# A change to a kernel

A Trainium2 kernel in Tile for eight cores. Each change is traced through the code before it is run; then its result is given, and at the end why.

## The inputs

From the reference program:

~~~python
D_MODEL = 1024
BATCH = 1
SEQ = 512
DEPTH = 1
CHUNK = 64
Q_BLOCK = 128
HEAD_DIM = 64
ROT_DIM = HEAD_DIM // 4
ROPE_THETA = 500000.0
RMS_EPS = 1e-6
A_HEADS = 4
A_QK_DIM = HEAD_DIM
A_V_DIM = 2 * HEAD_DIM
A_WIDTH = A_HEADS * A_V_DIM
B_HEADS = 8
B_QK_DIM = HEAD_DIM
B_LATENT = 128
B_OUT_DIM = HEAD_DIM
B_WIDTH = B_HEADS * B_OUT_DIM
IDX_HEADS = 8
IDX_DIM = 64
IDX_TOPK_MAX = 256
MIX_WIDTH = A_WIDTH + B_WIDTH
IN_SIZES = (A_HEADS * A_QK_DIM, A_HEADS * A_QK_DIM, A_HEADS * A_QK_DIM, A_HEADS * A_QK_DIM,
            A_HEADS * A_V_DIM,
            B_HEADS * B_QK_DIM, B_QK_DIM, B_LATENT, IDX_HEADS * IDX_DIM, IDX_DIM, IDX_HEADS)
N_IN = sum(IN_SIZES)
N_EXPERTS = 32
TOP_K = 4
D_FF = D_MODEL
SWIGLU_LIMIT = 7.0
SWIGLU_ALPHA = 1.702
EXPERT_BLOCK = 256
kernel_name = "hybrid_diffattn_dsa_moe_block"
_drawn_inputs = setup_float32
def setup_float32(seed: int = 0) -> dict:
    key = jax.random.key(0)
    ks = jax.random.split(key, 24)
    def nrm(k, shape, scale):
        return jax.random.normal(k, shape, jnp.float32) * scale
    D = D_MODEL
    return {
        "x": nrm(ks[0], (BATCH, SEQ, D), 1.0),
        "c": nrm(ks[1], (BATCH, D), 1.0),
        "norm1_g": 1.0 + nrm(ks[2], (DEPTH, D), 0.02),
        "norm2_g": 1.0 + nrm(ks[3], (DEPTH, D), 0.02),
        "w_ada": nrm(ks[4], (DEPTH, D, 6 * D), D ** -0.5),
        "b_ada": nrm(ks[5], (DEPTH, 6 * D), 0.02),
        "w_in": nrm(ks[6], (DEPTH, D, N_IN), D ** -0.5),
        "w_out": nrm(ks[7], (DEPTH, MIX_WIDTH, D), MIX_WIDTH ** -0.5),
        "a_q_norm_g": 1.0 + nrm(ks[8], (DEPTH, A_QK_DIM), 0.02),
        "a_k_norm_g": 1.0 + nrm(ks[9], (DEPTH, A_QK_DIM), 0.02),
        "a_lambda": nrm(ks[10], (DEPTH, 4, A_QK_DIM), 0.1),
        "a_sub_g": 1.0 + nrm(ks[11], (DEPTH, A_V_DIM), 0.02),
        "b_q_norm_g": 1.0 + nrm(ks[12], (DEPTH, B_QK_DIM), 0.02),
        "b_k_norm_g": 1.0 + nrm(ks[13], (DEPTH, B_QK_DIM), 0.02),
        "b_kv_norm_g": 1.0 + nrm(ks[14], (DEPTH, B_LATENT), 0.02),
        "b_w_uv": nrm(ks[15], (DEPTH, B_HEADS, B_LATENT, B_OUT_DIM), B_LATENT ** -0.5),
        "router_w": nrm(ks[16], (DEPTH, D, N_EXPERTS), D ** -0.5),
        "router_b": nrm(ks[17], (DEPTH, N_EXPERTS), 0.01),
        "w_gate": nrm(ks[18], (DEPTH, N_EXPERTS, D, D_FF), D ** -0.5),
        "b_gate": nrm(ks[19], (DEPTH, N_EXPERTS, D_FF), 0.01),
        "w_up": nrm(ks[20], (DEPTH, N_EXPERTS, D, D_FF), D ** -0.5),
        "b_up": nrm(ks[21], (DEPTH, N_EXPERTS, D_FF), 0.01),
        "w_down": nrm(ks[22], (DEPTH, N_EXPERTS, D_FF, D), D_FF ** -0.5),
        "b_down": nrm(ks[23], (DEPTH, N_EXPERTS, D), 0.01),
    }
def setup_float32(seed=0):
    import zlib
    import numpy as np
    out = dict(_drawn_inputs(seed))
    spreads = {}
    factors = {'a_q_norm_g': 5.706,
     'a_k_norm_g': 6.586,
     'b_q_norm_g': 8.0,
     'b_k_norm_g': 8.0,
     'b_kv_norm_g': 4.006,
     'router_b': 3.878,
     'b_gate': 28.45,
     'b_up': 35.23,
     'b_down': 31.874,
     'norm2_g': 2.901,
     'a_sub_g': 6.411}
    for name, (base, spread) in spreads.items():
        noise = np.random.default_rng([zlib.crc32(name.encode()), seed]).standard_normal(out[name].shape)
        drawn = base * np.exp(spread * noise) if base else spread * noise
        out[name] = __import__('jax').numpy.asarray(drawn.astype(out[name].dtype))
    for name, factor in factors.items():
        out[name] = (out[name] * factor).astype(out[name].dtype)
    return out
def setup_inputs():
    return {k: jnp.asarray(v).astype(jnp.bfloat16) for k, v in setup_float32(0).items()}
~~~

## The kernel

This version passes the check below. Parts that the changes do not touch are left out, as marked.

~~~python
import math
import numpy as np
import ml_dtypes
import concourse.bass as bass
import concourse.tile as tile
from concourse import mybir
BF = mybir.dt.bfloat16
F16 = mybir.dt.float16
F32 = mybir.dt.float32
I32 = mybir.dt.int32
AF = mybir.ActivationFunctionType
OP = mybir.AluOpType
AX = mybir.AxisListType
GROUPS = [list(range(8))]
EPS = 1e-6
NEG = -1.0e9
def input_shard_spec():
    s8 = ("core_a", "core_b", "hbm")
    return {
        "x": (None, s8, None),
        "w_ada": (None, None, s8),
        "b_ada": (None, s8),
# ... lines 23 to 47 left out
        for kb in range(4):
# ... lines 49 to 75 left out
def kernel(tc, ins, outs):
# ... lines 77 to 85 left out
    V, S, T, P, Y = nc.vector, nc.scalar, nc.tensor, nc.gpsimd, nc.sync
    mm = T.matmul
    def bc(ap, n):
        return ap.unsqueeze(2).to_broadcast([ap.shape[0], ap.shape[1], n])
    def bm(ap, n):
        return ap.unsqueeze(1).to_broadcast([ap.shape[0], n, ap.shape[1]])
    def allgather(dst, src, pattern, stream=None):
        with tc.collective(replica_groups=GROUPS, shared_outs=[dst], sems=1, stream=stream) as cc:
            (r,) = cc.sems
            cc.remote_dma_broadcast_einops(dst, src, remote_sem=r, repeat=pattern)
            trig = cc.last_trigger
            cc.wait_inc(r, 16, acquire=[dst])
        return trig
    def alltoall(dst, src, pattern, stream=None):
        with tc.collective(replica_groups=GROUPS, shared_outs=[dst], sems=1, stream=stream) as cc:
            (r,) = cc.sems
            cc.remote_dma_broadcast_einops(dst, src, remote_sem=r, rearrange=pattern)
            cc.wait_inc(r, 16, acquire=[dst])
    ENG = mybir.EngineType
    SYNC = mybir.DependencyInfo(mybir.DependencyClass.Sync, mybir.DependencyReason.DATA)
    def after(load, other):
        tc.add_manual_dep(load.ins, other.ins.name, SYNC, reason="the send goes first")
    RING = 12
    with tc.sbuf_pool(name="cst", bufs=1) as cp, tc.sbuf_pool(name="ring", bufs=RING) as rp, \
            tc.psum_pool(name="ps", bufs=8) as pp, tc.sbuf_pool(name="late", bufs=1) as pl:
        def bank(dt=F32, n=512):
            return pp.tile([128, n], dt, name="bank", tag="bank")
        def view(ps, n):
            return ps[:, 0:64 * n].rearrange("p (c t) -> p c t", t=64)
        def unit():
            return rp.tile([128, 8, 512], BF, name="u", tag="u")
        pid = Y.partition_id()
        pc = cp.tile([128, 314], F32, name="pc")
        mrow = cp.tile([1, 512], BF, name="mrow")
        c16 = cp.tile([128, 256], F16, name="c16")
        cbf = cp.tile([128, 640], BF, name="cbf")
        id16, rot16 = c16[:, 0:128], c16[:, 128:256]
        idb, blkb, upb, repb = cbf[:, 0:128], cbf[:, 128:256], cbf[:, 256:384], (cbf[:, 384:512], cbf[:, 512:640])
        ctab, stab, mcol, sel, idf = pc[:, 0:64], pc[:, 64:128], pc[:, 128:132], pc[:, 132:136], pc[:, 136:264]
        anti, want = pc[0:49, 264:313], pc[0:1, 313:314]
        onesb = cp.tile([128, 128], BF, name="onesb")
        epst = cp.tile([128, 1], F32, name="epst")
        modall = cp.tile([128, 8, 6], F32, name="modall")
        ebias = cp.tile([128, 96], F32, name="ebias")
        x1T = cp.tile([128, 8, 64], F32, name="x1T")
        md = modall[:].rearrange("p r f -> p (r f)")
        hall = cp.tile([128, 8, 8, 64], BF, name="hall")
        gall = cp.tile([32, 8, 64], BF, name="gall")
        selg = cp.tile([32, 4], BF, name="selg")
        h2 = pl.tile([128, 8, 64], F32, name="h2")
        h2h = pl.tile([128, 8, 64], F16, name="h2h")
        h2l = pl.tile([128, 8, 64], F16, name="h2l")
        h2b = pl.tile([128, 8, 64], BF, name="h2b")
        lgs = pl.tile([64, 4, 32], F32, name="lgs")
        v8r = pl.tile([64, 8], F32, name="v8r")
        nm = pl.tile([64, 4], F32, name="nm")
        cni = cp.tile([1, 8], I32, name="cni")
        cnx = cp.tile([1, 1], I32, name="cnx")
        gown = pl.tile([32, 64], BF, name="gown")
        rows2 = pl.tile([96, 128], BF, name="rows2")
        rotf = cp.tile([128, 128], F32, name="rotf")
        rw = pl.tile([128, 8, 32], BF, name="rw")
        rb = pl.tile([1, 32], BF, name="rb")
        dum = pl.tile([128, 1], F32, name="dum")
        dall = pl.tile([128, 8, 1], F32, name="dall")
        def rsq(dst, src, inv_n, tmp):
            S.activation(tmp, src, AF.Ln, bias=epst[:src.shape[0], :], scale=inv_n)
            S.activation(dst, tmp, AF.Exp, scale=-0.5)
# ... lines 154 to 158 left out
        def ghalf(e, hf):
            order.append(("g", e, hf))
            order.append(("u", e, hf))
# ... lines 162 to 167 left out
        def load_unit(dep=None, part=(0, 8)):
            kind, e, hf = key = order[0]
            if part[0] == 0:
                units[key] = unit()
            if part[1] == 8:
                order.pop(0)
            a_, b_ = part
            src = {"g": wgv, "u": wuvv, "d": wdv}[kind]
            i = Y.dma_start(out=units[key][:, a_:b_], in_=src[e, :, a_:b_, 512 * hf:512 * hf + 512])
            if dep is not None:
                after(i, dep)
        wrk = {ENG.PE, ENG.Activation, ENG.DVE, ENG.SP}
        with tc.manual_schedule(engines=wrk), tc.sbuf_pool(name="pa", bufs=1) as pa, tc.sbuf_pool(name="pw", bufs=1) as pw:
            xt = pa.tile([64, 1024], BF, name="xt")
            rowc = pa.tile([8, 128], BF, name="rowc")
            rows1 = pa.tile([22, 128], BF, name="rows1")
            rows3 = pa.tile([6, 128], BF, name="rows3")
            wuv = pa.tile([128, 8, 64], BF, name="wuv")
            lamv = pa.tile([128, 256], BF, name="lamv")
            def rowsof(ap, n):
                return ap.rearrange("o (r q) -> (o r) q", q=n)
            S.preload_act_table_set("natural_log_exp_and_others")
# ... lines 190 to 192 left out
            zrow = pa.tile([1, 256], BF, name="zrow")
# ... lines 194 to 198 left out
            def adav(k):
                u = ada[0 if k < 4 else 1][:].rearrange("p a b -> p (a b)")
                return u[:, (k % 4) * 768:(k % 4) * 768 + 768]
            def ldada(g_):
                Y.dma_start(out=ada[g_][:].rearrange("p a b -> p (a b)")[:, 0:3072].rearrange("p (k n) -> p k n", n=768),
                            in_=wav[:, 4 * g_:4 * g_ + 4, :])
# ... lines 205 to 217 left out
            wv_ = ins["w_in"][0].rearrange("(k p) n -> p k n", p=128)
            def ld(dst, lo, hi, dep=None):
                i = Y.dma_start(out=dst, in_=wv_[:, :, lo:hi])
                if dep is not None:
                    after(i, dep)
# ... lines 223 to 226 left out
            def warm(n, dep=None, cols=512):
                ps = bank()
                for i in range(n):
                    w_ = mm(ps[:, 0:cols], lhsT=idb, rhs=cbf[:, 0:cols], start=True, stop=True)
                    if dep is not None and i == 0:
                        after(w_, dep)
            tp = bank(BF)
            T.transpose(tp[:, 0:8], rowc[:], idb[0:8, 0:8])
            csl = pa.tile([128, 8], F32, name="csl")
            sl = pa.tile([128, 8], F32, name="sl")
            sl2 = pa.tile([128, 8], F32, name="sl2")
            shl = pa.tile([128, 8, 2], F16, name="shl")
# ... lines 239 to 248 left out
            xr = pa.tile([64, 1024], F32, name="xr")
            ssx = pa.tile([64, 1], F32, name="ssx")
            rx = pa.tile([64, 4], F32, name="rx")
# ... lines 252 to 265 left out
            cols = cp.tile([128, 28], F32, name="cols")
# ... lines 267 to 270 left out
            mown = pa.tile([128, 6], F32, name="mown")
# ... lines 272 to 288 left out
            gq = pa.tile([128, 4], F32, name="gq")
            V.tensor_scalar(gq[:], cols[:, 22:26], 0.125, None, OP.mult)
            gsub = pa.tile([128, 1], F32, name="gsub")
# ... lines 292 to 294 left out
            idf2 = pa.tile([128, 64], F32, name="idf2")
            V.tensor_tensor(idf2[:], repb[0][:, 0:64], repb[1][:, 0:64], OP.add)
            ikp = pa.tile([128, 2, 64], F16, name="ikp")
            qih = pa.tile([128, 4, 128], F16, name="qih")
            qil = pa.tile([128, 4, 128], F16, name="qil")
            qbd = pa.tile([128, 8, 128], F16, name="qbd")
            qbl = pa.tile([128, 8, 128], F16, name="qbl")
# ... lines 302 to 305 left out
            blkf = pa.tile([128, 128], F32, name="blkf")
            V.tensor_copy(blkf[:], blkb)
            onesf = pa.tile([128, 1], F32, name="onesf")
            V.memset(onesf[:], 1.0)
            ikall = pa.tile([128, 2, 8, 64], F16, name="ikall")
            kall = pa.tile([128, 10, 8, 64], F16, name="kall")
            vall = pa.tile([128, 5, 8, 64], F16, name="vall")
            kp = pa.tile([128, 10, 64], F16, name="kp")
            vp = pa.tile([128, 5, 64], F16, name="vp")
            g1c = pa.tile([128, 8], F32, name="g1c")
            V.scalar_tensor_tensor(g1c[:], md[:, 8:16], 1.0, n1g, OP.add, OP.mult)
            hT = [pa.tile([128, 4, 64], F32, name="hT%d" % i) for i in range(2)]
            hhi = [pa.tile([128, 4, 64], F16, name="hhi%d" % i) for i in range(2)]
            hlo = [pa.tile([128, 4, 64], F16, name="hlo%d" % i) for i in range(2)]
# ... lines 320 to 326 left out
            V.tensor_tensor(hlo[1][:], hT[1][:], hhi[1][:], OP.subtract)
            def proj(dst, w, col, m, hs):
                n = len(hs) * 8
                i = 0
                for h in hs:
                    for k in range(8):
                        mm(dst, lhsT=w[:, k, col:col + m], rhs=h[k // 4][:, k % 4, :], start=(i == 0), stop=(i == n - 1))
                        i += 1
            def ropemm(raw, nch):
                rp_ = bank()
                mm(rp_[:, 0:nch * 64], lhsT=rotf[:], rhs=raw, start=True, stop=True)
                return view(rp_, nch)
            def sbuf(ps, nch, eng=None):
                raw = pw.tile([128, nch, 64], F32, name="raw%d" % nch)
                S.copy(raw[:], view(ps, nch))
                return raw[:]
            def sumsq(ps, nch, ones, dt=F32):
                sq = pw.tile([128, 5 if dt == F32 else 8, 64], dt, name="sq%d" % (dt == F32), tag="sq%d" % (dt == F32))
                S.activation(sq[:, 0:nch], ps, AF.Square)
                ss = bank()
                mm(ss[:, 0:nch * 64], lhsT=ones, rhs=sq[:, 0:nch], start=True, stop=True)
                return view(ss, nch)
            def rstd(ssv, nch, inv_n):
                ln = pw.tile([128, 5, 64], F32, name="ln")
                rs = pw.tile([128, 5, 64], F32, name="rs")
                rsq(rs[:, 0:nch], ssv, inv_n, ln[:, 0:nch])
                return rs
# ... lines 354 to 359 left out
            i1 = pa.tile([128, 64], F32, name="i1")
            i2 = pa.tile([128, 64], F32, name="i2")
# ... lines 362 to 367 left out
            cf = front.__enter__()
            def share(i, dst, src, pattern):
                cf.remote_dma_broadcast_einops(dst, src, remote_sem=cf.sems[i], repeat=pattern)
                trig = cf.last_trigger
                cf.wait_inc(cf.sems[i], 16, acquire=[dst])
                return trig
            share(0, ikall[:], ikp[:], "R p a t -> S p a R t")
# ... lines 375 to 400 left out
            t1 = pw.tile([128, 5, 64], F32, name="t1")
            t2 = pw.tile([128, 5, 64], F32, name="t2")
# ... lines 403 to 409 left out
            wsel = pa.tile([128, 4], F32, name="wsel")
# ... lines 411 to 414 left out
            wdg = pa.tile([128, 4, 64], F32, name="wdg")
# ... lines 416 to 418 left out
            rels = {}
            def halves(ap, h):
                return ap.rearrange("p (r h t) -> p r h t", h=2, t=32)[:, :, h, :]
            def sc_qk(j):
                ps = bank()
                for i, (a, b) in enumerate(((qih, 0), (qih, 1), (qil, 0))):
                    mm(ps[:], lhsT=a[:, j, :], rhs=ikall[:, b], start=(i == 0), stop=(i == 2))
                rels[j] = pw.tile([128, 512], F32, name="rel%d" % j, tag="rel%d" % j)
                S.activation(rels[j][:], ps[:], AF.Relu)
            def sc_w(j):
                for h in range(2):
                    mm(sph[64 * h:64 * h + 64, :], lhsT=wdg[:, j, :], rhs=halves(rels[j][:], h), start=False, stop=(j == 3))
            mm(sph, lhsT=onesb[0:1, :], rhs=halves(mrow[:], 0), start=True, stop=False)
            sqk = pw.tile([128, 512], F32, name="sqk", tag="rel3")[:, 0:320].rearrange("p (c t) -> p c t", t=64)
# ... lines 433 to 441 left out
            kn = pw.tile([128, 5, 64], F32, name="kn")
# ... lines 443 to 449 left out
            t1 = pw.tile([128, 5, 64], F32, name="t1")
            t2 = pw.tile([128, 5, 64], F32, name="t2")
# ... lines 452 to 460 left out
            sc0 = pa.tile([128, 256], F32, name="sc0")
            S.copy(sc0[:], sph)
            ROUNDS = 11
            wka = pa.tile([128, 256], F32, name="wka")
            wkb = pa.tile([128, 256], F32, name="wkb")
            selb = pa.tile([128, 256], BF, name="selb")
            lst = pa.tile([128, 8 * ROUNDS], F32, name="lst")
            lts = pa.tile([49, 128], F32, name="lts")
            mgd = pa.tile([128, 49], F32, name="mgd")
            thr = pa.tile([128, 1], F32, name="thr")
            cnt = pa.tile([128, 1], F32, name="cnt")
            bad = pa.tile([1, 1], I32, name="bad")
            fulla, fullb = xr[:, 0:512], xr[:, 512:1024]
            def topk():
                cur = sph
                for r in range(ROUNDS):
                    v8 = lst[:, 8 * r:8 * r + 8]
                    yield V.max(v8, cur)
                    nxt = wka if r % 2 == 0 else wkb
                    if r < ROUNDS - 1:
                        yield V.match_replace(nxt[:], v8, cur, -3.0e38)
                    cur = nxt[:]
            def topk_end1():
                lt = bank()
                T.transpose(lt[0:49, 0:128], lst[:, 39:88], idf)
                V.tensor_copy(lts[:, 0:64], lt[0:49, 64:128])
                V.tensor_copy(lts[:, 64:128], lt[0:49, 0:64])
            def topk_end1b():
                rv = bank()
                mm(rv[:, 0:49], lhsT=lts[:], rhs=anti, start=True, stop=True)
                V.tensor_tensor(mgd[:], rv[:, 0:49], lst[:, 39:88], OP.min)
                V.tensor_reduce(thr[:], mgd[:], AX.X, OP.max)
                V.tensor_scalar(thr[:], thr[:], 0.5 * NEG, None, OP.max)
                V.tensor_scalar(wka[:], sc0[:], thr[:, 0:1], 0.0, OP.is_ge, OP.add, accum_out=cnt[:])
            def topk_end2():
                tot = bank()
                mm(tot[0:1, 0:1], lhsT=cnt[:], rhs=onesf[:], start=True, stop=True)
                V.tensor_scalar(selb[:], sc0[:], thr[:, 0:1], NEG, OP.is_lt, OP.mult)
                V.tensor_scalar(bad[:], tot[0:1, 0:1], want, None, OP.not_equal)
# ... lines 500 to 519 left out
            def step(n):
                for _ in range(n):
                    i = next(tk, None)
                    if i is not None:
                        last[0] = i
            def qproj(u, cs, ps):
                for c in cs:
                    proj(view(ps, 4)[:, c, :], u, 128 * c, 128, both)
            def qfin1(gi, psq, rs):
                kn = pw.tile([128, 512], F32, name="qkn%d" % (gi // 2), tag="rel%d" % (gi // 2))[:, 0:256].rearrange("p (c t) -> p c t", t=64)
                V.scalar_tensor_tensor(kn, psq, gq[:, gi:gi + 1], rs[:, 0:4], OP.mult, OP.mult)
                t1 = pw.tile([128, 512], F32, name="qt%d" % (gi // 2), tag="rel%d" % (2 + gi // 2))[:, 0:256].rearrange("p (c t) -> p c t", t=64)
                P.tensor_tensor(t1, kn, bm(ctab, 4), OP.mult)
                return t1, ropemm(kn, 4)
            def qfin2(half, t1, rpv):
                t2 = pw.tile([128, 4, 64], F32, name="qu%d" % half, tag="qu")
                V.tensor_tensor(t2[:], rpv, bm(stab, 4), OP.mult)
                P.tensor_tensor(t1, t1, t2[:], OP.add)
                for hf in range(2):
                    pr, cr = slice(64 * hf, 64 * hf + 64), slice(64 * hf, 64 * hf + 64)
                    S.copy(qbd[pr, 4 * half:4 * half + 4, cr], t1[pr])
                    P.tensor_tensor(qbl[pr, 4 * half:4 * half + 4, cr], t1[pr], qbd[pr, 4 * half:4 * half + 4, cr], OP.subtract)
# ... lines 542 to 568 left out
            lp = pa.tile([128, 2, 64], F32, name="lp")
            l2 = pa.tile([128, 2], F32, name="l2")
            neglam = pa.tile([128, 1], F32, name="neglam")
            lv = lamv[:].rearrange("p (a b d) -> p a b d", a=2, b=2)
            wuvs = pa.tile([128, 512], F16, name="wuvs")
# ... lines 574 to 580 left out
            vtok = pa.tile([128, 4, 512], F16, name="vtok")
            vb = pa.tile([128, 4, 512], F16, name="vb")
            g2c = pa.tile([128, 8], F32, name="g2c")
            P.tensor_scalar(g2c[:], md[:, 32:40], 1.0, None, OP.add)
            P.tensor_tensor(g2c[:], g2c[:], n2g, OP.mult)
            lgc = pa.tile([64, 32], F32, name="lgc")
            rc2 = pa.tile([64, 2], F32, name="rc2")
            shf = pa.tile([128, 8], F16, name="shf")
            shr = pa.tile([128, 8], F32, name="shr")
            shb = pa.tile([128, 2, 8, 64], F16, name="shb")
# ... lines 591 to 594 left out
            mx = pa.tile([128, 8], F32, name="mx")
            sm = pa.tile([128, 8], F32, name="sm")
            rc = pa.tile([128, 8], F32, name="rc")
            dg = pa.tile([128, 8, 128], F16, name="dg")
            pj = {}
            def vtokens(kb):
                tp = bank(F16, 512)
                for c in range(4):
                    T.transpose(tp[:, 128 * c:128 * c + 128], vall[:, c, 2 * kb:2 * kb + 2, :], id16)
                S.copy(vtok[:, kb, :], tp[:, 0:512])
            def vlat(kb):
                ps = bank()
                mm(ps[:], lhsT=vall[:, 4, 2 * kb:2 * kb + 2, :], rhs=wuvs[:], start=True, stop=True)
                S.copy(vb[:, kb, :], ps[:])
            def scores(j):
                ps = bank()
                kc = min(j, 4)
                mm(ps[:], lhsT=qbd[:, j, :], rhs=kall[:, kc], start=True, stop=False)
                mm(ps[:], lhsT=qbd[:, j, :], rhs=kall[:, 5 + kc], start=False, stop=False)
                if j < 4:
                    mm(ps[:], lhsT=onesb[0:1, :], rhs=mrow[:], start=False, stop=False)
                mm(ps[:], lhsT=qbl[:, j, :], rhs=kall[:, kc], start=False, stop=(j < 4))
                return ps
            def rowmax(j, ps):
                V.tensor_reduce(mx[:, j:j + 1], ps[:], AX.X, OP.max, negate=True)
            def expo(j, ps):
                p = pw.tile([128, 512], F16, name="p%d" % (j % 4))
                S.activation(p[:], ps[:], AF.Exp, bias=mx[:, j:j + 1], accum_out=sm[:, j:j + 1])
                pj[j] = p
            def diag(j):
                V.reciprocal(rc[:, j:j + 1], sm[:, j:j + 1])
                if 2 <= j < 4:
                    V.tensor_scalar(dg[:, j, :], id16, rc[:, j:j + 1], neglam[:, 0:1], OP.mult, OP.mult)
                else:
                    V.tensor_scalar(dg[:, j, :], id16, rc[:, j:j + 1], None, OP.mult)
            def transmm(js):
                ps = bank()
                for kb in range(4):
                    for i, j in enumerate(js):
                        mm(ps[:, 128 * kb:128 * kb + 128], lhsT=pj[j][:, 128 * kb:128 * kb + 128], rhs=dg[:, j, :],
                           start=(i == 0), stop=(i == len(js) - 1))
                return ps
            def transev(ps, nm_, eng):
                pt = pw.tile([128, 4, 128], F16, name=nm_, tag=nm_)
                dst = pt[:].rearrange("p a b -> p (a b)")
                if eng is S:
                    S.copy(dst, ps[:])
                else:
                    V.tensor_copy(dst, ps[:])
                return pt
            abA = pa.tile([128, 4, 64], F16, name="abA")
            abB = [pa.tile([128, 2, 64], F16, name="abB%d" % i) for i in range(2)]
# ... lines 647 to 684 left out
            for half in range(2):
                mm(mps[half][:, 0:256], lhsT=onesb[0:1, :], rhs=zrow[:], start=True, stop=False)
            def outp(src, ks, sp):
                for half in range(2):
                    for dch in range(4):
                        for i, k in enumerate(ks):
                            mm(view(mps[half], 4)[:, dch, :], lhsT=uo[half][:, k, 128 * dch:128 * dch + 128], rhs=src[:, i, :],
                               start=False, stop=(sp and k == ks[-1] and dch == 3))
# ... lines 693 to 727 left out
            sq = pw.tile([128, 8, 64], BF, name="sqx", tag="sq0")
            ss = bank()
            sc = bank()
            xg = [pw.tile([128, 512], F32, name="xg%d" % i, tag="rel%d" % i)[:, 0:256].rearrange("p (c t) -> p c t", t=64) for i in range(2)]
            mx1 = pw.tile([128, 512], F32, name="mx1", tag="rel2")[:, 0:256].rearrange("p (c t) -> p c t", t=64)
# ... lines 733 to 745 left out
            r2 = pa.tile([128, 2, 64], F32, name="r2")
# ... lines 747 to 782 left out
        with tc.manual_schedule(engines=moe), tc.sbuf_pool(name="pm", bufs=1) as pm:
            while len(order) > 24 - RING:
                load_unit(tr_g)
            iot = pm.tile([128, 256], BF, name="iot")
            P.iota(iot[:], pattern=[[1, 256]], base=1, channel_multiplier=0, allow_small_or_imprecise_dtypes=True)
            xe = [pm.tile([128, 8, 256], BF, name="xe%d" % i) for i in range(2)]
            gt = [pm.tile([128, 8, 256], BF, name="gt%d" % i) for i in range(2)]
            ut = pm.tile([128, 8, 256], BF, name="ut")
            th = pm.tile([128, 8, 256], BF, name="th")
            ty = [pm.tile([128, 8, 256], BF, name="ty%d" % i) for i in range(2)]
            y = [pm.tile([128, 2, 1024], BF, name="y%d" % i) for i in range(3)]
            pt = [pm.tile([128, 2, 512], BF, name="ptm%d" % i) for i in range(4)]
            pe = [pm.tile([128, 4, 256], BF, name="pe%d" % i) for i in range(4)]
            pg = pm.tile([128, 4, 256], BF, name="peg")
            p01 = pm.tile([128, 8, 512], BF, name="p01")
            S.activation(nm[:, 3:4], nm[:, 1:2], AF.Tanh)
            after(V.memset(th[:, :, 0:128], 0.0), op_g)
            for t_ in (th[:, :, 128:256], gt[0][:], ut[:], gt[1][:], ty[0][:], ty[1][:], y[0][:, 1], y[1][:, 1], y[2][:, 1]):
                after(P.memset(t_.bitcast(F32), 0.0), tr_g)
            for i in range(4):
                after(P.memset(pt[i][:, 1, 0:1], 0.0), tr_g)
            x1p = pm.tile([128, 8, 64], F32, name="x1p")
            h2t = [pm.tile([128, 4, 512], BF, name="h2t%d" % i) for i in range(2)]
            go = pm.tile([128, 4, 4], F32, name="go")
            mk = pm.tile([128, 4, 4], BF, name="mk")
            ovd = nc.dram_tensor("overflow_part", [128, 8, 512], BF)
            cnm = pm.tile([1, 1], F32, name="cnm")
            posx = pm.tile([128, 4, 1], F32, name="posx")
            gox = pm.tile([128, 4, 1], F32, name="gox")
            ebx = pm.tile([128, 3, 8], F32, name="ebx")
            gsc = pm.tile([128, 8], F32, name="gsc")
            pos = pm.tile([128, 4, 4], F32, name="pos")
# ... lines 815 to 817 left out
            def h2tok_t(b):
                tpb[b] = bank(BF, 1024)
                for dch in range(8):
                    T.transpose(tpb[b][:, 128 * dch:128 * dch + 128], hall[:, dch, 2 * b:2 * b + 2, :], idb)
            def h2tok_c(b):
                S.copy(h2t[0][:, b, :], tpb[b][:, 0:512])
                V.tensor_copy(h2t[1][:, b, :], tpb[b][:, 512:1024])
# ... lines 825 to 840 left out
            nreg = {}
            cnt_ = {}
            def load_counts(nm_, eng, kind, at=slice(0, 4), top=256):
                cnt_[nm_] = nc.values_load_multi_w_load_instructions(cni[0:1, at], engines=[kind], min_val=1, max_val=top,
                                                                         skip_runtime_bounds_check_because="the counts are clamped to 1..256 as they are written")[1]
            def regs(nm_, eng, e, shapes):
                srs = [eng.shape_register(8 * i + e) for i in range(len(shapes))]
                eng.move_shape(srs, [f(cnt_[nm_][e]) for f in shapes])
                for i, r in enumerate(srs):
                    nreg[nm_, 4 * i + e] = r
            def sh_n(n):
                return [(1, n)]
            def sh_half(n):
                return [(1, n), (256, 4)]
            def sh_512(n):
                return [(1, ((n - 1) >> 7) * 511 + 1)]
            def sh_128(n):
                return [(1, ((n - 1) >> 7) * 127 + 1)]
            def regs_t(e):
                regs("t", T, e, (sh_n, sh_512, sh_128))
            def regs_s(e):
                regs("s", S, e, (sh_n, sh_512))
            def regs_v(e):
                regs("v", V, e, (sh_n, sh_half))
            def onehot(e):
                for b in range(4):
                    V.tensor_scalar(pe[e][:, b, :], iot[:], pos[:, b, e:e + 1], None, OP.is_equal)
# ... lines 868 to 883 left out
            V.tensor_copy(ebias[:], tp[:, 0:96])
            def dyn(ap, nm_, i):
                return ap.shape_from_register(nreg[nm_, i])
            def gather(e):
                x_, pe_ = xe[e % 2], pe[e]
                for dch in range(8):
                    ps = bank()
                    for b in range(4):
                        mm(dyn(ps[:, 0:256], "t", e), lhsT=h2t[dch // 4][:, b, 128 * (dch % 4):128 * (dch % 4) + 128],
                           rhs=dyn(pe_[:, b, :], "t", e), start=(b == 0), stop=(b == 3))
                    if dch % 4 != 1:
                        S.activation(dyn(x_[:, dch, :], "s", e), dyn(ps[:, 0:256], "s", e), AF.Copy)
                    else:
                        V.tensor_copy(dyn(x_[:, dch, :], "v", e), dyn(ps[:, 0:256], "v", e))
            def scatter_onehot(e):
                for b in range(4):
                    S.activation(pg[:, b, :], pe[e][:, b, :], AF.Copy, scale=go[:, b, e:e + 1])
            def scatter_t(e):
                pt_ = pt[e]
                tpp = bank(BF, 1024)
                for b in range(4):
                    T.transpose(tpp[:, 128 * b:128 * b + 128], pg[:, b, 0:128], idb)
                S.copy(pt_[:, 0, :], tpp[:, 0:512])
                ps = bank()
                for b in range(4):
                    mm(dyn(ps[:, 128 * b:128 * b + 128], "t", 8 + e), lhsT=pg[:, b, 128:256], rhs=dyn(idb, "t", 8 + e), start=True, stop=True)
                S.activation(dyn(pt_[:, 1, :], "s", 4 + e), dyn(ps[:], "s", 4 + e), AF.Copy)
            def gateup(e, hf):
                x_, a = xe[e % 2], gt[e % 2]
                for f in range(4 * hf, 4 * hf + 4):
                    pg_, pu_ = bank(), bank()
                    for dst, kind in ((pg_, "g"), (pu_, "u")):
                        w = units[kind, e, hf][:, :, 128 * (f % 4):128 * (f % 4) + 128]
                        for k in range(8):
                            mm(dyn(dst[:, 0:256], "t", e), lhsT=w[:, k, :], rhs=dyn(x_[:, k, :], "t", e), start=(k == 0), stop=(k == 7))
                    gd, ud = dyn(a[:, f, :], "v", e), dyn(ut[:, f, :], "v", e)
                    V.tensor_scalar(gd, dyn(pg_[:, 0:256], "v", e), ebias[:, 8 * e + f:8 * e + f + 1], 7.0, OP.add, OP.min)
                    V.tensor_scalar(ud, dyn(pu_[:, 0:256], "v", e), ebias[:, 32 + 8 * e + f:33 + 8 * e + f], 7.0, OP.add, OP.min)
                    S.activation(dyn(th[:, f, :], "s", e), dyn(a[:, f, :], "s", e), AF.Tanh, scale=0.851)
                ff = slice(4 * hf, 4 * hf + 4)
                uh = dyn(ut[:, ff, :], "v", 4 + e)
                V.tensor_scalar(uh, uh, -7.0, 1.0, OP.max, OP.add)
            def swish(e, hf):
                a, ff, c0 = gt[e % 2], slice(4 * hf, 4 * hf + 4), slice(0, 128)
                V.tensor_tensor(ut[:, ff, c0], ut[:, ff, c0], a[:, ff, c0], OP.mult)
                V.scalar_tensor_tensor(a[:, ff, c0], th[:, ff, c0], 1.0, ut[:, ff, c0], OP.add, OP.mult)
                au, aa, at = (t_[:, ff, 128:256] for t_ in (ut, a, th))
                with tc.If(cnt_["p"][e] > 128, preferred_fallthrough_block=False):
                    P.tensor_tensor(au, au, aa, OP.mult)
                    P.tensor_tensor(at, at, au, OP.mult)
                    P.tensor_tensor(aa, at, au, OP.add)
            def down(e, chunks=range(8)):
                a, t_ = gt[e % 2], ty[e % 2]
                for dch in chunks:
                    w = units["d", e, dch // 4][:, :, 128 * (dch % 4):128 * (dch % 4) + 128]
                    ps = bank()
                    for f in range(8):
                        mm(dyn(ps[:, 0:256], "t", e), lhsT=w[:, f, :], rhs=dyn(a[:, f, :], "t", e), start=(f == 0), stop=(f == 7))
                    bia = ebias[:, 64 + 8 * e + dch:65 + 8 * e + dch]
                    if dch % 2 == 0:
                        V.tensor_scalar(dyn(t_[:, dch, :], "v", e), dyn(ps[:, 0:256], "v", e), 0.5, bia, OP.mult, OP.add)
                    else:
                        S.activation(dyn(t_[:, dch, :], "s", e), dyn(ps[:, 0:256], "s", e), AF.Identity, scale=0.5, bias=bia)
            def totok(e, hvs=(0, 1)):
                t_, y_ = ty[e % 2], y[e % 3]
                for q in hvs:
                    tpy = bank(BF)
                    for i in range(4):
                        T.transpose(tpy[:, 128 * i:128 * i + 128], t_[:, 4 * q + i, 0:128], idb)
                    if q == 0:
                        S.copy(y_[:, 0, 0:512], tpy[:, 0:512])
                    else:
                        V.tensor_copy(y_[:, 0, 512:1024], tpy[:, 0:512])
                for q in hvs:
                    ps = bank()
                    for i in range(4):
                        mm(dyn(ps[:, 128 * i:128 * i + 128], "t", 8 + e), lhsT=t_[:, 4 * q + i, 128:256], rhs=dyn(idb, "t", 8 + e), start=True, stop=True)
                    S.activation(dyn(y_[:, 1, 512 * q:512 * q + 512], "s", 4 + e), dyn(ps[:], "s", 4 + e), AF.Copy)
            def combine(es, dch, extra=None):
                ps = bank()
                n = len(es)
                for i, e in enumerate(es):
                    mm(ps[:], lhsT=y[e % 3][:, 0, 128 * dch:128 * dch + 128], rhs=pt[e][:, 0, :], start=(i == 0), stop=False)
                if extra is not None:
                    mm(ps[:], lhsT=idb, rhs=extra, start=False, stop=False)
                for i, e in enumerate(es):
                    mm(dyn(ps[:], "t", 4 + e), lhsT=y[e % 3][:, 1, 128 * dch:128 * dch + 128], rhs=dyn(pt[e][:, 1, :], "t", 4 + e), start=False, stop=(i == n - 1))
                return ps
# ... lines 972 to 976 left out
            with tc.If(more > 0):
                xo, to, po = xe[1][:], gt[1][:], pt[3]
                gv, uv, tv = ut[:, 0, :], ut[:, 1, :], th[:, 0, :]
                dt_, yt = ty[1][:, 0, :], ty[1][:, 1, :].rearrange("p (c d) -> p c d", c=2)
                st = [y[i][:].rearrange("p a b -> p (a b)")[:, 0:1024].rearrange("p (k n) -> p k n", k=8) for i in range(3)]
# ... lines 982 to 984 left out
                V.tensor_copy(gsc[:].rearrange("p (k two) -> p k two", two=2)[:, :, 1], md[:, 40:48].rearrange("p (k two) -> p k two", two=2)[:, :, 1])
                def one(ap, i):
                    return ap[:, bass.ds(i, 1), :].rearrange("p o n -> p (o n)")
                def stage(dst, src, ei, i):
                    P.dma_start(out=dst, in_=src[bass.ds(ei, 1), :, :, bass.ds(i * 128, 128)].rearrange("o p k n -> (o p) k n"))
                with tc.For_i(0, 4, 1) as ei:
# ... lines 991 to 1035 left out
            for e in range(4):
# ... lines 1037 to 1046 left out
                if e > 0:
                    down(e - 1)
                    scatter_onehot(e)
# ... lines 1050 to 1057 left out
                scatter_t(e)
                if e > 0:
                    totok(e - 1)
            for dch in range(8):
                ps = combine((0, 1, 2), dch)
                if dch % 2 == 0:
                    S.copy(p01[:, dch, :], ps[:])
                else:
                    V.tensor_scalar(p01[:, dch, :], ps[:], md[:, 40 + dch:41 + dch], None, OP.mult)
# ... lines 1067 to 1072 left out
            oo = pm.tile([128, 2, 256], BF, name="oo")
# ... lines 1074 to 1079 left out
            with tc.collective(replica_groups=GROUPS, shared_outs=rsv + oav, sems=4) as cc:
                def send(hf, ds_):
                    for d_ in ds_:
                        dch = 4 * hf + d_
                        dst = part[hf][:, :, (0, 2, 1, 3)[d_], :]
                        gcol = md[:, 40 + dch:41 + dch]
                        if d_ % 2 == 0:
                            ps = combine((3,), dch, p01[:, dch, :])
                            S.activation(dst, ps[:].rearrange("p (s t) -> p s t", t=64), AF.Copy, scale=gcol)
                        else:
                            ps = combine((3,), dch)
                            V.scalar_tensor_tensor(dst, ps[:].rearrange("p (s t) -> p s t", t=64), gcol,
                                                   p01[:, dch, :].rearrange("p (s t) -> p s t", t=64), OP.mult, OP.add)
                def post(hf):
                    cc.remote_dma_broadcast_einops(rsv[hf], part[hf], remote_sem=cc.sems[hf], rearrange="R p S k t -> S p R k t")
                down(3, range(6))
                totok(3, (0,))
                down(3, range(6, 8))
                send(0, (0, 1))
                totok(3, (1,))
# ... lines 1100 to 1122 left out
~~~

## The check

Each version is built for the chip and then run in the instruction-level simulator with its race detector on. The run must end, and the outputs must be finite and agree with the reference within bounds. A version can fail by a data race, a semaphore race, a deadlock, NaN or inf, wrong values, a read of memory that it has not written, or a refusal by the build. The simulator fills memory that was never written with NaN and refuses most reads of bytes that still belong to an earlier tile. Tile gives a tile its slot at its first write; tiles of one tag take their slots in the order in which the code first writes them, while other ready work may be reordered; a deadlock over slots is found when the kernel is built. The race detector takes semaphore waits and drains, with what follows from them, as order. Queue order serves between TensorE's matmuls and transposes, except in the row-tile case below; on another engine it does not order a compute instruction's write after an earlier compute instruction's read, whatever the distance. It also counts as data races, when nothing orders them, two engines on one PSUM bank and 32-partition quadrant, reads included; two matmuls from different row tiles of one tiling mode into one bank and quadrant; and two Pool instructions in which different Q7 cores both read or both write the same 16 partitions, the cores being counted from each operand's start partition. A wait on an engine's compute instruction covers its earlier compute instructions. Most reads of SBUF or PSUM bytes last written under another tensor's name are refused, padding included.

## Change 1, to the kernel above

~~~diff
--- before.py
+++ after.py
@@ -789,18 +789,19 @@
             gt = [pm.tile([128, 8, 256], BF, name="gt%d" % i) for i in range(2)]
             ut = pm.tile([128, 8, 256], BF, name="ut")
             th = pm.tile([128, 8, 256], BF, name="th")
-            ty = [pm.tile([128, 8, 256], BF, name="ty%d" % i) for i in range(2)]
-            y = [pm.tile([128, 2, 1024], BF, name="y%d" % i) for i in range(3)]
-            pt = [pm.tile([128, 2, 512], BF, name="ptm%d" % i) for i in range(4)]
+            ty = pm.tile([128, 8, 256], BF, name="ty")
+            tc_ = pm.tile([128, 8, 768], BF, name="tc_")
+            yc = pm.tile([128, 6, 1024], BF, name="yc")
+            ptc = pm.tile([128, 6, 512], BF, name="ptc")
+            pt3 = pm.tile([128, 2, 512], BF, name="pt3")
             pe = [pm.tile([128, 4, 256], BF, name="pe%d" % i) for i in range(4)]
-            pg = pm.tile([128, 4, 256], BF, name="peg")
+            pgc = pm.tile([128, 4, 768], BF, name="pgc")
             p01 = pm.tile([128, 8, 512], BF, name="p01")
             S.activation(nm[:, 3:4], nm[:, 1:2], AF.Tanh)
             after(V.memset(th[:, :, 0:128], 0.0), op_g)
-            for t_ in (th[:, :, 128:256], gt[0][:], ut[:], gt[1][:], ty[0][:], ty[1][:], y[0][:, 1], y[1][:, 1], y[2][:, 1]):
+            for t_ in (th[:, :, 128:256], gt[0][:], ut[:], pgc[:], ty[:], tc_[:], gt[1][:], yc[:, 1:6]):
                 after(P.memset(t_.bitcast(F32), 0.0), tr_g)
-            for i in range(4):
-                after(P.memset(pt[i][:, 1, 0:1], 0.0), tr_g)
+            after(P.memset(pt3[:, 1, 0:1], 0.0), tr_g)
             x1p = pm.tile([128, 8, 64], F32, name="x1p")
             h2t = [pm.tile([128, 4, 512], BF, name="h2t%d" % i) for i in range(2)]
             go = pm.tile([128, 4, 4], F32, name="go")
@@ -857,11 +858,26 @@
             def sh_128(n):
                 return [(1, ((n - 1) >> 7) * 127 + 1)]
             def regs_t(e):
-                regs("t", T, e, (sh_n, sh_512, sh_128))
+                regs("t", T, e, (sh_n,) if e < 3 else (sh_n, sh_512, sh_128))
             def regs_s(e):
-                regs("s", S, e, (sh_n, sh_512))
+                regs("s", S, e, (sh_n,) if e < 3 else (sh_n, sh_512))
             def regs_v(e):
                 regs("v", V, e, (sh_n, sh_half))
+            def regs_pack(nm_, eng, base, kinds):
+                c_ = cnt_[nm_]
+                last = (c_[0] + c_[1] + c_[2] - 1) >> 7
+                todo = [(k, j, w) for k, w in enumerate(kinds) for j in range(1, 6)]
+                for lo in range(0, len(todo), 4):
+                    part_ = todo[lo:lo + 4]
+                    srs = [eng.shape_register(base + 5 * k + j - 1) for k, j, w in part_]
+                    eng.move_shape(srs, [[(1, ((last + (8 - j)) >> 3) * (w - 1) + 1)] for k, j, w in part_])
+                    for sr, (k, j, w) in zip(srs, part_):
+                        nreg[nm_, "pack", w, j] = sr
+            def packed(nm_, e):
+                c_ = cnt_[nm_]
+                return bass.ds(0, 256) if e == 0 else bass.ds(c_[0], 256) if e == 1 else bass.ds(c_[0] + c_[1], 256)
+            def dynp(ap, nm_, w, j):
+                return ap if j == 0 else ap.shape_from_register(nreg[nm_, "pack", w, j])
             def onehot(e):
                 for b in range(4):
                     V.tensor_scalar(pe[e][:, b, :], iot[:], pos[:, b, e:e + 1], None, OP.is_equal)
@@ -897,17 +913,51 @@
                         V.tensor_copy(dyn(x_[:, dch, :], "v", e), dyn(ps[:, 0:256], "v", e))
             def scatter_onehot(e):
                 for b in range(4):
-                    S.activation(pg[:, b, :], pe[e][:, b, :], AF.Copy, scale=go[:, b, e:e + 1])
-            def scatter_t(e):
-                pt_ = pt[e]
+                    if e == 3:
+                        dst = src = dyn(pe[e][:, b, :], "s", e)
+                    else:
+                        dst, src = pgc[:, b, packed("s", e)], pe[e][:, b, :]
+                    S.activation(dst, src, AF.Copy, scale=go[:, b, e:e + 1])
+            def scatter_t3():
                 tpp = bank(BF, 1024)
                 for b in range(4):
-                    T.transpose(tpp[:, 128 * b:128 * b + 128], pg[:, b, 0:128], idb)
-                S.copy(pt_[:, 0, :], tpp[:, 0:512])
+                    T.transpose(tpp[:, 128 * b:128 * b + 128], pe[3][:, b, 0:128], idb)
+                S.copy(pt3[:, 0, :], tpp[:, 0:512])
                 ps = bank()
                 for b in range(4):
-                    mm(dyn(ps[:, 128 * b:128 * b + 128], "t", 8 + e), lhsT=pg[:, b, 128:256], rhs=dyn(idb, "t", 8 + e), start=True, stop=True)
-                S.activation(dyn(pt_[:, 1, :], "s", 4 + e), dyn(ps[:], "s", 4 + e), AF.Copy)
+                    mm(dyn(ps[:, 128 * b:128 * b + 128], "t", 11), lhsT=pe[3][:, b, 128:256], rhs=dyn(idb, "t", 11), start=True, stop=True)
+                S.activation(dyn(pt3[:, 1, :], "s", 7), dyn(ps[:], "s", 7), AF.Copy)
+            def pack_t():
+                for j in range(6):
+                    ps = bank()
+                    for b in range(4):
+                        mm(dynp(ps[:, 128 * b:128 * b + 128], "t", 128, j), lhsT=pgc[:, b, 128 * j:128 * j + 128],
+                           rhs=dynp(idb, "t", 128, j), start=True, stop=True)
+                    if j % 2 == 0:
+                        S.activation(dynp(ptc[:, j, :], "s", 512, j), dynp(ps[:], "s", 512, j), AF.Copy)
+                    else:
+                        V.tensor_copy(dynp(ptc[:, j, :], "v", 512, j), dynp(ps[:], "v", 512, j))
+            def pack_y():
+                for j in range(6):
+                    for q in range(2):
+                        ps = bank()
+                        for i in range(4):
+                            mm(dynp(ps[:, 128 * i:128 * i + 128], "t", 128, j), lhsT=tc_[:, 4 * q + i, 128 * j:128 * j + 128],
+                               rhs=dynp(idb, "t", 128, j), start=True, stop=True)
+                        dst = yc[:, j, 512 * q:512 * q + 512]
+                        if q == 0:
+                            S.activation(dynp(dst, "s", 512, j), dynp(ps[:], "s", 512, j), AF.Copy)
+                        else:
+                            V.tensor_copy(dynp(dst, "v", 512, j), dynp(ps[:], "v", 512, j))
+            def combine_packed(dch):
+                ps = bank()
+                for j in range(6):
+                    mm(dynp(ps[:], "t", 512, j), lhsT=yc[:, j, 128 * dch:128 * dch + 128], rhs=dynp(ptc[:, j, :], "t", 512, j),
+                       start=(j == 0), stop=(j == 5))
+                if dch % 2 == 0:
+                    S.copy(p01[:, dch, :], ps[:])
+                else:
+                    V.tensor_scalar(p01[:, dch, :], ps[:], md[:, 40 + dch:41 + dch], None, OP.mult)
             def gateup(e, hf):
                 x_, a = xe[e % 2], gt[e % 2]
                 for f in range(4 * hf, 4 * hf + 4):
@@ -933,41 +983,38 @@
                     P.tensor_tensor(at, at, au, OP.mult)
                     P.tensor_tensor(aa, at, au, OP.add)
             def down(e, chunks=range(8)):
-                a, t_ = gt[e % 2], ty[e % 2]
+                a = gt[e % 2]
                 for dch in chunks:
                     w = units["d", e, dch // 4][:, :, 128 * (dch % 4):128 * (dch % 4) + 128]
                     ps = bank()
                     for f in range(8):
                         mm(dyn(ps[:, 0:256], "t", e), lhsT=w[:, f, :], rhs=dyn(a[:, f, :], "t", e), start=(f == 0), stop=(f == 7))
                     bia = ebias[:, 64 + 8 * e + dch:65 + 8 * e + dch]
+                    dst = dyn(ty[:, dch, :], "v" if dch % 2 == 0 else "s", e)
                     if dch % 2 == 0:
-                        V.tensor_scalar(dyn(t_[:, dch, :], "v", e), dyn(ps[:, 0:256], "v", e), 0.5, bia, OP.mult, OP.add)
+                        V.tensor_scalar(dst, dyn(ps[:, 0:256], "v", e), 0.5, bia, OP.mult, OP.add)
                     else:
-                        S.activation(dyn(t_[:, dch, :], "s", e), dyn(ps[:, 0:256], "s", e), AF.Identity, scale=0.5, bias=bia)
-            def totok(e, hvs=(0, 1)):
-                t_, y_ = ty[e % 2], y[e % 3]
-                for q in hvs:
-                    tpy = bank(BF)
-                    for i in range(4):
-                        T.transpose(tpy[:, 128 * i:128 * i + 128], t_[:, 4 * q + i, 0:128], idb)
-                    if q == 0:
-                        S.copy(y_[:, 0, 0:512], tpy[:, 0:512])
-                    else:
-                        V.tensor_copy(y_[:, 0, 512:1024], tpy[:, 0:512])
-                for q in hvs:
-                    ps = bank()
-                    for i in range(4):
-                        mm(dyn(ps[:, 128 * i:128 * i + 128], "t", 8 + e), lhsT=t_[:, 4 * q + i, 128:256], rhs=dyn(idb, "t", 8 + e), start=True, stop=True)
-                    S.activation(dyn(y_[:, 1, 512 * q:512 * q + 512], "s", 4 + e), dyn(ps[:], "s", 4 + e), AF.Copy)
-            def combine(es, dch, extra=None):
+                        S.activation(dst, dyn(ps[:, 0:256], "s", e), AF.Identity, scale=0.5, bias=bia)
+            def place(e):
+                V.tensor_copy(tc_[:, :, packed("v", e)], ty[:])
+            def totok3(q):
+                tpy = bank(BF)
+                for i in range(4):
+                    T.transpose(tpy[:, 128 * i:128 * i + 128], ty[:, 4 * q + i, 0:128], idb)
+                if q == 0:
+                    S.copy(yc[:, 0, 0:512], tpy[:, 0:512])
+                else:
+                    V.tensor_copy(yc[:, 0, 512:1024], tpy[:, 0:512])
                 ps = bank()
-                n = len(es)
-                for i, e in enumerate(es):
-                    mm(ps[:], lhsT=y[e % 3][:, 0, 128 * dch:128 * dch + 128], rhs=pt[e][:, 0, :], start=(i == 0), stop=False)
+                for i in range(4):
+                    mm(dyn(ps[:, 128 * i:128 * i + 128], "t", 11), lhsT=ty[:, 4 * q + i, 128:256], rhs=dyn(idb, "t", 11), start=True, stop=True)
+                S.activation(dyn(yc[:, 1, 512 * q:512 * q + 512], "s", 7), dyn(ps[:], "s", 7), AF.Copy)
+            def combine3(dch, extra=None):
+                ps = bank()
+                mm(ps[:], lhsT=yc[:, 0, 128 * dch:128 * dch + 128], rhs=pt3[:, 0, :], start=True, stop=False)
                 if extra is not None:
                     mm(ps[:], lhsT=idb, rhs=extra, start=False, stop=False)
-                for i, e in enumerate(es):
-                    mm(dyn(ps[:], "t", 4 + e), lhsT=y[e % 3][:, 1, 128 * dch:128 * dch + 128], rhs=dyn(pt[e][:, 1, :], "t", 4 + e), start=False, stop=(i == n - 1))
+                mm(dyn(ps[:], "t", 7), lhsT=yc[:, 1, 128 * dch:128 * dch + 128], rhs=dyn(pt3[:, 1, :], "t", 7), start=False, stop=True)
                 return ps
             gather(0)
             onehot(1)
@@ -975,10 +1022,10 @@
             more = nc.values_load(cnx[0:1, 0:1], engines=every, min_val=0, max_val=1,
                                   skip_runtime_bounds_check_because="the flag is the result of a comparison")
             with tc.If(more > 0):
-                xo, to, po = xe[1][:], gt[1][:], pt[3]
+                xo, to, po, pg = xe[1][:], gt[1][:], pt3, pe[2]
                 gv, uv, tv = ut[:, 0, :], ut[:, 1, :], th[:, 0, :]
-                dt_, yt = ty[1][:, 0, :], ty[1][:, 1, :].rearrange("p (c d) -> p c d", c=2)
-                st = [y[i][:].rearrange("p a b -> p (a b)")[:, 0:1024].rearrange("p (k n) -> p k n", k=8) for i in range(3)]
+                dt_, yt = tc_[:, 0, 0:256], tc_[:, 1, 0:256].rearrange("p (c d) -> p c d", c=2)
+                st = [yc[:, i, :].rearrange("p (k n) -> p k n", k=8) for i in range(3)]
                 x4 = xo.rearrange("p (h q) n -> p h q n", h=2)
                 V.memset(p01[:], 0.0)
                 V.memset(gsc[:], 1.0)
@@ -1044,9 +1091,17 @@
                     scatter_onehot(0)
                 elif e < 3:
                     onehot(e + 1)
+                if e == 3:
+                    scatter_t3()
                 if e > 0:
                     down(e - 1)
-                    scatter_onehot(e)
+                    place(e - 1)
+                    if e < 3:
+                        scatter_onehot(e)
+                if e == 3:
+                    pack_y()
+                    for dch in range(4):
+                        combine_packed(dch)
                 gateup(e, 1)
                 if e == 0:
                     for hf in range(2):
@@ -1055,15 +1110,14 @@
                 if e < 3:
                     gather(e + 1)
                 swish(e, 1)
-                scatter_t(e)
-                if e > 0:
-                    totok(e - 1)
-            for dch in range(8):
-                ps = combine((0, 1, 2), dch)
-                if dch % 2 == 0:
-                    S.copy(p01[:, dch, :], ps[:])
-                else:
-                    V.tensor_scalar(p01[:, dch, :], ps[:], md[:, 40 + dch:41 + dch], None, OP.mult)
+                if e == 2:
+                    regs_pack("t", T, 12, (128, 512))
+                    regs_pack("s", S, 8, (512,))
+                    regs_pack("v", V, 8, (512,))
+                    pack_t()
+                    scatter_onehot(3)
+            for dch in range(4, 8):
+                combine_packed(dch)
             ovu = unit()
             ovt = ovu[:].rearrange("p a b -> p (a b)").rearrange("p (k t) -> p k t", k=8)
             again = nc.values_load(cnx[0:1, 0:1], engines=[ENG.Pool], min_val=0, max_val=1)
@@ -1084,19 +1138,19 @@
                         dst = part[hf][:, :, (0, 2, 1, 3)[d_], :]
                         gcol = md[:, 40 + dch:41 + dch]
                         if d_ % 2 == 0:
-                            ps = combine((3,), dch, p01[:, dch, :])
+                            ps = combine3(dch, p01[:, dch, :])
                             S.activation(dst, ps[:].rearrange("p (s t) -> p s t", t=64), AF.Copy, scale=gcol)
                         else:
-                            ps = combine((3,), dch)
+                            ps = combine3(dch)
                             V.scalar_tensor_tensor(dst, ps[:].rearrange("p (s t) -> p s t", t=64), gcol,
                                                    p01[:, dch, :].rearrange("p (s t) -> p s t", t=64), OP.mult, OP.add)
                 def post(hf):
                     cc.remote_dma_broadcast_einops(rsv[hf], part[hf], remote_sem=cc.sems[hf], rearrange="R p S k t -> S p R k t")
                 down(3, range(6))
-                totok(3, (0,))
+                totok3(0)
                 down(3, range(6, 8))
                 send(0, (0, 1))
-                totok(3, (1,))
+                totok3(1)
                 send(0, (2, 3))
                 post(0)
                 send(1, range(4))
~~~

### Trace

1. The diff, hunk by hunk.
 - Tiles of `pm`: `ty` goes from two buffers to one. `tc_`, `yc`, `ptc`, `pt3` and `pgc` replace `y`, `pt` and `pg`, and the Pool memsets follow.
 - Registers: `regs_t` and `regs_s` make one shape for e < 3. `regs_pack` writes shape registers from base 12 (T), 8 (S) and 8 (V). `packed` gives runtime offsets and `dynp` gives shapes.
 - Scatter: one-hots for e < 3 go into `pgc`; `pe[3]` is scaled in place. `scatter_t3`, `pack_t`, `pack_y` and `combine_packed` use tag `bank`.
 - `down` writes `ty`, `place` copies it into `tc_`, and `totok3` and `combine3` serve expert 3.
 - Overflow branch: staging moves to `tc_`, `yc`, `pe[2]` and `pt3`.
 - The expert loop and the `combine_packed` loop are reordered, and `send` calls `combine3`. No semaphore is written by hand.

2. Packed offsets. `cnt_` lies in 1..256. With counts 60, 70, 65 the windows start at 0, 60 and 130, each 256 wide. With 256, 256, 256 the last window is 512..768, which ends exactly at the tile's width. Columns of `pe[e]` past the count are zero, provided the positions are as gather already needs. Each later expert overwrites the tail of the one before, and the rest of `pgc` was zeroed. Bounds hold.

3. Does `place` copy garbage? `down(e)` writes only n columns of `ty`; the rest is memset zero or an earlier expert's value, so finite. Expert 2's tail meets zero one-hot columns. All of `tc_` is in the memset list. No NaN enters there.

4. Pack shapes. Sum 195 gives last = 194 >> 7 = 1. For j = 1, (1+7)>>3 = 1 gives shapes 128 and 512. For j = 2, (1+6)>>3 = 0 gives 1. For j = 5, last = 5 is needed, a sum above 640. `ptc[:, j, 0]` is written even when the shape is 1, and `combine_packed` then reads one column. `yc[:, 1:6]` is memset, so its 128-column weights are written bytes. `yc[:, 0]` is written whole, since `dynp` at j = 0 returns the full view. Closed.

5. PSUM: `combine_packed` opens with j = 0, start=True over 512 columns, and later j accumulate on a prefix. In `pack_t` four start=True matmuls share a bank on disjoint columns. The Trainium skill says first_mm clears bits and not data, and nothing accumulates there. Each bank is fresh from `bank()`. Closed.

6. `pe[3]` scaled in place: `gather(3)` at e = 2 reads it before `scatter_onehot(3)` in program order, and Tile tracks that overlap. `scatter_t3` then reads the scaled values. `pe[2]` as `pg` in the overflow branch comes before `onehot(2)` at e = 1. Closed.

7. Shape register numbers. Existing ids are `8 * i + e`. For e = 3, T has 3, 11, 19; S has 3, 11; V has 3, 11. `regs_pack` uses `base + 5 * k + j - 1`: T gets 12..16 and 17..21, S gets 8..12, V gets 8..12. T 19 is both ("t", 11) and pack 512 j = 3. S 11 is both ("s", 7) and pack j = 4. V 11 is both ("v", 7) and pack j = 4.

8. Is the order harmful? `gather(3)` at e = 2 looks up ("t", 3), ("s", 3) and ("v", 3) in `nreg`, so the e = 3 registers are set before it, and `regs_pack` follows in the same trip. With last = 1, V 11 becomes [(1, 1)] in place of [(1, n), (256, 4)]. A `gateup(3, hf)` traced after that would run `V.tensor_scalar(uh, uh, -7.0, 1.0, OP.max, OP.add)` on too few elements, so expert 3's up values would miss their clamp and +1. At the latest `gateup(3, 1)` in trip e = 3 stands after it. That gives finite wrong values, unless the left-out lines at the loop head load the registers again. T 19 and S 11 mostly hold 1 either way while c3 is at most 128.

9. Space, since the growth is not small. Bytes per partition of the old group: ty 8192, y 12288, pt 8192, pg 2048, which is 30720. The new group: ty 4096, tc_ 12288, yc 12288, ptc 6144, pt3 2048, pgc 6144, which is 43008. Growth is 12288.

10. The total while `pm` is open, printed tiles only. `cst`, `ring` and `late` all enclose it.
 - Ring: 12 × 8192 = 98304.
 - `cst`: pc 1256, mrow 1024, c16 512, cbf 1280, onesb 256, modall 192, ebias 384, x1T 2048, hall 8192, gall 1024, rotf 512, cols 112, small ones 48; about 16840.
 - `late`: h2 2048, h2h, h2l and h2b 3072, lgs 512, rw 512, rows2 256, gown 128, small ones about 148; about 6676.
 - `pm`: the new group 43008, iot 512, xe 8192, gt 8192, ut 4096, th 4096, pe 8192, p01 8192, x1p 2048, h2t 8192, oo 1024, small ones 324; 96068.
 - Sum: 217888.

11. Against the limit. The Trainium skill's SBUF page gives 224 KiB active less a 16 KiB descriptor scratch, about 208 KiB, which is 212992 bytes. This kernel issues Pool DMAs (`P.dma_start` in `stage`), so the scratch is in use. The new sum is 4896 bytes over before padding and before left-out tiles. The old sum was 205600, which fits with 7392 to spare, so the count agrees with a passing base. Growth of 12288 exceeds that room. Can two of these tiles share bytes? Each is a separate name in a bufs=1 pool, so each has its own slot; only the ring rotates, and `RING = 12` is unchanged. The first version's pools `pa` and `pw` are closed by then and do not count.

12. Remaining places. `place` on V and `scatter_onehot` on S write SBUF at runtime offsets in 2-byte steps, aligned to the element. The Pool engine touches no PSUM. `dyn(..., "t", 11)` and ("s", 7) are still defined for e = 3, and no code uses the dropped e < 3 entries.

13. Weighing. The space excess comes from printed tiles and is met when the pools are laid out, before anything runs. The register overlap would show only in a run, as wrong values in expert 3. The remaining doubt is the exact usable limit: with several KiB more than the page states, the kernel would build and the register clash would decide. The forecast is a refusal by the build for lack of SBUF, with wrong values second.

Verdict before the run: the build refuses it (chance of passing: 12 in 100).

### Result

The version was refused by the build.

~~~text
ValueError: Not enough space for pool "pm" with 93.875 kb per partition, max_allocated=0 in MemoryType.SB. There was 88.71875 kb per partition left
Pool allocated at kernel.py:783
~~~

## Trying a fix

Steps 9 to 11 found it: "pm" asks 93.875 kb against 88.71875, so 5280 bytes must go. `pgc` (6144) fits in `yc[:, 3:6]`, already zeroed, unstaged and free until `pack_y`. Steps 7 and 8's register clash needs disjoint ids too.

~~~diff
--- before.py
+++ after.py
@@ -796,9 +796,9 @@
             pt3 = pm.tile([128, 2, 512], BF, name="pt3")
             pe = [pm.tile([128, 4, 256], BF, name="pe%d" % i) for i in range(4)]
-            pgc = pm.tile([128, 4, 768], BF, name="pgc")
+            pgc = yc[:, 3:6, :].rearrange("p a b -> p (a b)").rearrange("p (c n) -> p c n", n=768)
             p01 = pm.tile([128, 8, 512], BF, name="p01")
             S.activation(nm[:, 3:4], nm[:, 1:2], AF.Tanh)
             after(V.memset(th[:, :, 0:128], 0.0), op_g)
-            for t_ in (th[:, :, 128:256], gt[0][:], ut[:], pgc[:], ty[:], tc_[:], gt[1][:], yc[:, 1:6]):
+            for t_ in (th[:, :, 128:256], gt[0][:], ut[:], ty[:], tc_[:], gt[1][:], yc[:, 1:6]):
                 after(P.memset(t_.bitcast(F32), 0.0), tr_g)
             after(P.memset(pt3[:, 1, 0:1], 0.0), tr_g)
@@ -870,5 +870,5 @@
                 for lo in range(0, len(todo), 4):
                     part_ = todo[lo:lo + 4]
-                    srs = [eng.shape_register(base + 5 * k + j - 1) for k, j, w in part_]
+                    srs = [eng.shape_register(base + 8 * k + j - 1) for k, j, w in part_]
                     eng.move_shape(srs, [[(1, ((last + (8 - j)) >> 3) * (w - 1) + 1)] for k, j, w in part_])
                     for sr, (k, j, w) in zip(srs, part_):
@@ -1112,7 +1112,7 @@
                 swish(e, 1)
                 if e == 2:
-                    regs_pack("t", T, 12, (128, 512))
-                    regs_pack("s", S, 8, (512,))
-                    regs_pack("v", V, 8, (512,))
+                    regs_pack("t", T, 4, (128, 512))
+                    regs_pack("s", S, 4, (512,))
+                    regs_pack("v", V, 12, (512,))
                     pack_t()
                     scatter_onehot(3)
~~~

The pool falls to 87.875 kb, 864 bytes under the room. `pack_t` reads the view in trip 2 before `pack_y` rewrites it in trip 3; what stays in unused blocks of `yc` is finite and meets zeros of `ptc`. Pack ids become 4..8 and 12..16 on T, 4..8 on S and 12..16 on V, clear of 3, 11 and 19. The risks are runtime slices of a rearranged view, the number of general registers, and faults in left-out lines; passing is likelier than not. Chance of passing: 69 in 100.

The patched version passed the check.

The run confirms that `pm` now fits and that the build and the check accept `pgc` as a view of `yc`; the patched version was not run on a chip. The patch cures the shortage for the check and keeps the packing, but `pack_y` cannot refill blocks 3 to 5 before `pack_t` has read them. That the overflow branch leaves `yc[:, 3:6]` alone rests partly on left-out lines. No run tested the new register ids alone.

## Why change 1 failed

A pool is laid out when the kernel is built, and every pool still open around it keeps its own bytes. In `pm`, opened with `bufs=1`, each tag has one slot, and the default tag is the tile's name. The printed tiles of `pm` have different names and no `tag=`, so they share bytes only where the code makes one a view of another. Before the change the old group was 12288 bytes smaller, which is more than the shortage, so `pm` fitted.

On a chip. The build refuses this version, so no program exists and nothing reaches a chip.

The trace in hindsight. Steps 9 to 11 decide it, and they hold. Step 11's estimate of the excess was 384 bytes below the build's figure, which padding or left-out tiles may explain. Step 11 asks whether two tiles can share bytes and looks only at slots; a view gives sharing where lifetimes allow it, as the patched version shows. The result settles step 13's doubt about the usable limit.

The register clash of steps 7 and 8 was never run alone. Whether it does harm depends on the left-out loop head, as step 8 says. In the patched version the pack ids are apart from those of expert 3: 4 to 8 and 12 to 16 on T, 4 to 8 on S, and 12 to 16 on V, against 3, 11 and 19. Step 12's claim that dropped entries go unused also rests partly on left-out lines.

To carry over. When a change adds or widens tiles in a pool, add up bytes per partition of every pool open at that point, each tag's largest tile times its `bufs`, against the roughly 208 KiB that the Trainium skill's SBUF page leaves.
